# A change to a kernel

A Trainium2 kernel in raw Bass. Each change is traced through the code before it is run; then its result is given, and at the end why.

## The inputs

From the reference program:

~~~python
D_MODEL = 2048
BATCH = 1
SEQ = 256
DEPTH = 1
CHUNK = 64
D_MIX = D_MODEL
D_LRU = D_MIX // 2
D_POOL = D_MIX - D_LRU
LRU_HEADS = 16
LRU_HEAD_DIM = D_LRU // LRU_HEADS
CONV_WIDTH = 4
LRU_C = 8.0
POOL_WINDOWS = (2, 4, 8, 16)
POOL_GROUPS = len(POOL_WINDOWS)
POOL_GROUP_DIM = D_POOL // POOL_GROUPS
D_FF = ((8 * D_MODEL + 3 * 256 - 1) // (3 * 256)) * 256
N_MOD = 6
EPS = 1e-6
RET_HEADS = 4
RET_HEAD_DIM = 256
RET_WIDTH = RET_HEADS * RET_HEAD_DIM
RET_CHUNK = 128
RET_ROPE_THETA = 10000.0
MOBA_HEADS = 8
MOBA_HEAD_DIM = 128
MOBA_WIDTH = MOBA_HEADS * MOBA_HEAD_DIM
MOBA_BLOCK = 256
MOBA_TOPK = 3
MOBA_Q_CHUNK = 64
ROPE_THETA = 500000.0
ROT_DIM = MOBA_HEAD_DIM // 4
D_FF_2 = 5632
CONV_WIDTH_2 = 3
IN_SIZES = (RET_WIDTH, RET_WIDTH, RET_WIDTH, RET_WIDTH,
            MOBA_WIDTH, MOBA_WIDTH, MOBA_WIDTH,
            D_MODEL, D_MODEL)
IN_TOTAL = sum(IN_SIZES)
_drawn_inputs = setup_inputs
def setup_inputs(seed=0):
    out = dict(first_inputs(seed))
    for name, value in second_inputs(seed + 1).items():
        if name != "x":
            out[name + "_2"] = value
    return out
def setup_inputs(seed=0):
    import zlib
    import numpy as np
    out = dict(_drawn_inputs(seed))
    spreads = {}
    factors = {'g_norm_mix': 3.073,
     'b_conv': 3.804,
     'b_rg_a': 8.0,
     'b_rg_i': 8.0,
     'g_norm_ffn': 3.075,
     'ret_norm_w_2': 3.356,
     'conv_b_2': 8.0}
    for name, (base, spread) in spreads.items():
        noise = np.random.default_rng([zlib.crc32(name.encode()), seed]).standard_normal(out[name].shape)
        drawn = base * np.exp(spread * noise) if base else spread * noise
        out[name] = __import__('jax').numpy.asarray(drawn.astype(out[name].dtype))
    for name, factor in factors.items():
        out[name] = (out[name] * factor).astype(out[name].dtype)
    return out
~~~

## The kernel

This version passes the check below. Parts that the changes do not touch are left out, as marked.

~~~python
from contextlib import ExitStack
import concourse.bass as bass
import concourse.mybir as mybir
import numpy as np
F32 = mybir.dt.float32
F32R = mybir.dt.float32r
ACT = mybir.ActivationFunctionType
ALU = mybir.AluOpType
AX = mybir.AxisListType
P = 128
T = 256
D = 2048
DB = D // P
SLAB = 256
CHUNKS = 4
KT = DB // CHUNKS
RAW = 8
RING = 4
EPS = 1e-6
# ... lines 20 to 32 left out
CONV_2 = 3
BIG = 3.0e38
IN_SLABS = (2 * D_LRU + D_LRU) // SLAB
OUT_SLABS = D // SLAB
# ... lines 37 to 39 left out
ADA_FIRST = 4
ADA_RING = 8
RIDE_RING = 5
def _rides():
    at = {S: ([0, 1, 2, 3], []) for S in range(5)}
    at.update({5: ([0, 1, 2, 3], [3]), 6: ([0, 1, 2, 3], [1, 2, 3])})
    for S in range(7, 13):
        at[S] = ([0, 1, 2] if (S - 7) % 3 < 2 else [0, 1, 2, 3], [2, 3])
    for S in range(13, 19):
        at[S] = ([0, 1, 2, 3], [3] if (S - 7) % 3 < 2 else [2, 3])
    for S in range(20, 30):
        at[S] = ([0, 1, 2] if S % 5 < 4 else [0, 1, 2, 3], [])
# ... lines 52 to 54 left out
RIDE_SLABS = RIDE_AT[-1][0] + 1
# ... lines 56 to 58 left out
    first = (part - ADA_FIRST) * DB
# ... lines 60 to 62 left out
    done = {"vector": ADA_FIRST * DB, "tensor": 0}
# ... lines 64 to 72 left out
V_SLABS = [*range(8, 12), *range(20, 24)]
# ... lines 74 to 86 left out
        self.base, self.done = 0, 0
# ... lines 88 to 91 left out
        self.outer, self.per = self.base + self.done, per
        self.base, self.done = self.outer + i * per, 0
    def leave(self, turns):
        assert self.done == self.per, (self.done, self.per)
        self.base, self.done = self.outer + turns * self.per, 0
def build(nc, dram, out):
    ctx = ExitStack()
    def at(name, shape, offset, dt=F32):
        return nc.alloc_sbuf_tensor_at(name, shape, dt, offset=offset)
# ... lines 101 to 107 left out
    H_AT = place(DB * 2 * T * 4)
    h_s = at("h_s", [P, DB, 2, T], H_AT, F32R)
    MID = place(DB * 2 * T * 4)
    x_t = at("x_t", [P, DB, T], place(DB * T * 4))
    low = at("low", [P, 2, 2, T], place(2 * 2 * T * 4))
# ... lines 113 to 117 left out
    ident = at("ident", [P, P], place(P * 4))
    ones = at("ones", [P, P], place(P * 4))
    gain = at("gain", [P, DB], place(DB * 4))
# ... lines 121 to 134 left out
    RSTD = place(1024)
    rstd = at("rstd", [P, T], RSTD)
    F = place(0)
    mid_s = at("mid_s", [P, DB, 2, T], MID, F32R)
# ... lines 139 to 152 left out
    PAD = CONV - 1
# ... lines 154 to 156 left out
    WPAD = 16
# ... lines 158 to 165 left out
    rope_m = at("rope_m", [ROT, 2, T], F + 34816)
    decay = at("decay", [P, RET_HEADS, T], F + 36864)
    cmask = at("cmask", [P, 3 * P], F + 40960)
    prob = at("prob", [P, 2, 3 * P], F + 42496)
# ... lines 170 to 175 stand in the diff
    assert F + 49504 <= nc.sbuf_usable_end, (F + 49504, nc.sbuf_usable_end)
    def col(name, k=0, n=1):
        a = PARAMS[name][0] + k
        return par[:, a:a + n]
    ps = ctx.enter_context(nc.psum_tensor("ps", [P, 2, 2, 512], F32))
    pm = [ctx.enter_context(nc.psum_tensor(f"pm{k}", [P, 512], F32)) for k in range(4)]
    def sem(name):
        return ctx.enter_context(nc.semaphore(name))
# ... lines 184 to 188 left out
    evacuated = sem("evacuated")
# ... lines 190 to 193 left out
    ident_loaded = sem("ident_loaded")
# ... lines 195 to 201 left out
    row_copied = sem("row_copied")
    row_turned = sem("row_turned")
    mod_ready = sem("mod_ready")
# ... lines 205 to 210 stand in the diff
    norm_t = sem("norm_t")
    norm_hi = sem("norm_hi")
    h_ready = sem("h_ready")
# ... lines 214 to 260 left out
    dve_step = sem("dve_step")
    S_IN = 0
    S_OUT = S_IN + IN_SLABS
    S_FFN = S_OUT + OUT_SLABS
    FFN_SPAN = sum(2 * n + OUT_SLABS for n in FFN_GROUPS)
    S_IN2 = S_FFN + FFN_SPAN
    S_MERGE = S_IN2 + IN2_SLABS
    S_OUT2 = S_MERGE + OUT_SLABS
    S_FFN2 = S_OUT2 + OUT_SLABS
# ... lines 270 to 273 left out
        S, pairs = first, 0
# ... lines 275 to 279 left out
        for first in (S_FFN, S_FFN2):
# ... lines 281 to 288 left out
        def load(pair, c, src, kt=KT):
# ... lines 290 to 371 left out
    def _(pe):
        def slab(S, s, acts, kt=KT, guard=None, tok=False, rides=False):
            if not (isinstance(S, int) and S < 2):
                pe.wait_ge(evacuated, evac_count_of(S) - 1)
            for c in range(CHUNKS):
                if guard is not None:
                    guard(c)
                multiply(CHUNKS * S + c, c, s, acts, c * kt, kt, c == 0, c == CHUNKS - 1, tok)
                if rides:
                    multiply_rides(S, c)
        def multiply(G, slot, s, acts, k0, kt, first, last, tok=False):
            pe.wait_ge(lo_ready, G + 1)
            for k in range(kt):
                start, stop = first and k == 0, last and k == kt - 1
                for b in range(2):
                    if tok:
                        pe.matmul(ps[:, s, b, :], acts[:, k0 + k, 0, b * P:(b + 1) * P],
                                  split[:, slot, k, :, :].rearrange("p h n -> p (h n)"), start=start, stop=False)
                        mm = pe.matmul(ps[:, s, b, 0:SLAB], acts[:, k0 + k, 1, b * P:(b + 1) * P],
                                       split[:, slot, k, 0, :], start=False, stop=stop)
                    else:
                        pe.matmul(ps[:, s, b, :], split[:, slot, k, 0, b * P:(b + 1) * P],
                                  acts[:, k0 + k, :, :].rearrange("p h t -> p (h t)"), start=start, stop=False)
                        mm = pe.matmul(ps[:, s, b, 0:T], split[:, slot, k, 1, b * P:(b + 1) * P],
                                       acts[:, k0 + k, 0, :], start=False, stop=stop)
            mm.then_inc(chunk_used, 1)
        offset = [0]
        def evac_count_of(S):
            return S + offset[0]
        def turn_ada(part, parity, added):
            pe.wait_ge(ada_added, added)
            for j in range(8):
                mm = pe.matmul(pm[3][:, 8 * parity + j:8 * parity + j + 1], acc[:, parity, j * P:(j + 1) * P],
                               ones[:, 0:1], start=True, stop=True)
            mm.then_inc(ada_turned, 1)
# ... lines 407 to 411 left out
        def multiply_rides(S, c):
            for piece, at in enumerate(RIDE_AT):
                if at == (S, c, "tensor"):
                    part, slot = ADA_FIRST + piece // DB, piece % RIDE_RING
                    first = piece == _pieces(part, "tensor")[0]
# ... lines 417 to 419 left out
                    for j in range(2):
                        mm = pe.matmul(pm[j][0:1, :], c_act[:, piece % DB:piece % DB + 1], ride[:, slot, j * 512:(j + 1) * 512],
                                       start=first, stop=False)
                    mm.then_inc(ada_multiplied, 1)
            for part in RIDE_PARTS:
                if (TURN_AT[part], 1) == (S, c):
# ... lines 426 to 428 left out
                    for j in range(2):
                        mm = pe.matmul(pm[j][0:1, :], ones[:, 0:1], acc[:, part % 2, j * 512:(j + 1) * 512],
                                       start=not _pieces(part, "tensor"), stop=True)
# ... lines 432 to 441 stand in the diff
        pe.wait_ge(c_ready, 1)
        for part in range(ADA_FIRST):
            if part == 0:
                sum_squares(0)
# ... lines 446 to 448 left out
        def gates(q):
# ... lines 450 to 454 left out
            for b in range(2):
                blk = 2 * q + b
                pe.matmul(pm[b][:, 0:T], rg_a[:, blk, :], xc[:, blk, :], start=True, stop=True)
                mm = pe.matmul(pm[b][:, T:2 * T], rg_i[:, blk, :], xc[:, blk, :], start=True, stop=True)
            mm.then_inc(gates_mm, 1)
        def pool_product(g):
# ... lines 461 to 463 left out
            for b in range(2):
                for k in range(2):
                    mm = pe.matmul(pm[2][:, b * T:(b + 1) * T], w_pool[:, g, k, b * P:(b + 1) * P],
                                   val[:, g % 2, k, :], start=(k == 0), stop=(k == 1))
            mm.then_inc(pool_mm, 1)
# ... lines 469 to 474 left out
        def mixed(c):
            pe.wait_ge(pool_ready if c < 2 else y_ready, 2 * (c % 2 + 1))
# ... lines 477 to 490 stand in the diff
                def hidden(c):
                    pe.wait_ge(mid_ready, (first == S_FFN2) * (FB // 2) + pairs + -(-kt * (c + 1) // 2))
                slab(down, 0, mid_s, kt, guard=hidden)
                slab(down + 1, 1, mid_s, kt)
# ... lines 495 to 503 stand in the diff
                pe.wait_ge(tables_loaded, 16 * 5)
            if j >= 1:
                pe.wait_ge(rotated, j)
            pe.matmul(pm[0][0:ROT, :], perm[:, :], qk_m[0:ROT, 2 * (j % 4):2 * (j % 4) + 2, j // 4, :],
# ... lines 508 to 515 left out
        def moba_turn(h):
# ... lines 517 to 519 left out
            pe.wait_ge(ident_loaded, 16)
            for j in range(3):
                mm = pe.transpose(pm[2][:, j * P:(j + 1) * P], prob[:, h % 2, j * P:(j + 1) * P], ident[:, :])
            mm.then_inc(turned, 1)
# ... lines 524 to 531 left out
        def ret_score(h):
# ... lines 533 to 537 left out
            for k in range(2):
                mm = pe.matmul(pm[0][:, T:3 * P], qk_r[:, h, 1, k, P:T], qk_r[:, h, 0, k, P:T],
                               start=(k == 0), stop=(k == 1))
            mm.then_inc(ret_scores, 1)
        def ret_out(h):
# ... lines 543 to 546 left out
            for e in range(2):
                c0 = h * RET_DIM + e * P
                pe.matmul(pm[1][:, e * T:(e + 1) * T], v_r[:, 0, c0:c0 + P], prob[:, h % 2, 0:T], start=True, stop=False)
                mm = pe.matmul(pm[1][:, e * T + P:(e + 1) * T], v_r[:, 1, c0:c0 + P], prob[:, h % 2, T:3 * P],
                               start=False, stop=True)
            mm.then_inc(ret_mm, 1)
        def ret_sum(h):
            pe.wait_ge(ret_squared, h + 1)
            if h >= 1:
                pe.wait_ge(ret_var, h)
# ... lines 557 to 563 stand in the diff
                moba_out(q - 15)
            if 0 <= q - 14 < 8:
                moba_turn(q - 14)
# ... lines 567 to 576 left out
        with pe.Fori(0, OUT_SLABS) as m:
            for s, acts in ((0, o_r), (1, o_m)):
                pe.wait_ge(evacuated, m * 2 + S_MERGE + s - 1)
                for c in range(2):
                    multiply(m * CHUNKS + CHUNKS * S_MERGE + 2 * s + c, 2 * s + c, s, acts, c * KT, KT, c == 0, c == 1)
        offset[0] = OUT_SLABS
        def merged(c):
            pe.wait_ge(merged_ready, 2 * (c + 1))
        for q in range(2):
            slab(S_OUT2 + q, q, h_s, guard=merged if q == 0 else None)
# ... lines 587 to 594 stand in the diff
            G = 2 * CHUNKS * pair + CHUNKS * s + c
            act.wait_ge(raw_loaded[CHUNKS * s + c], 16 * (pair + 1))
            if not (isinstance(pair, int) and G < RING):
                act.wait_ge(chunk_used, G - RING + 1)
            act.activation(split[:, c, 0:kt, 0, :], raw[:, CHUNKS * s + c, 0:kt, :], ACT.Copy).then_inc(hi_ready, 1)
        def copy_low(E, s, used):
            act.wait_ge(chunk_used, used)
            if not (isinstance(E, int) and E < 2):
                act.wait_ge(evacuated, E - 1)
            act.activation(low[:, s, :, :], ps[:, s, :, T:2 * T], ACT.Copy).then_inc(low_copied, 1)
        offset = [0]
        def turn(pair, s, mid=None, kt_next=KT):
            for c in range(CHUNKS):
                if s == 0:
                    convert(pair, 1, c, kt_next)
                else:
                    convert(pair + 1, 0, c, kt_next)
                if mid is not None:
                    mid(c)
            S = 2 * pair + s
            copy_low(S + offset[0], s, CHUNKS * S + CHUNKS)
        def last_turn(pair, s):
            S = 2 * pair + s
            copy_low(S + offset[0], s, CHUNKS * S + CHUNKS)
        def turn_rows(S, c):
            for i, part in enumerate(RIDE_PARTS):
                if (TURN_AT[part], 1) == (S, c):
                    act.wait_ge(ada_turned, part + 1)
                    for j in range(2):
                        row = act.activation(acc[0:1, part % 2, j * 512:(j + 1) * 512], pm[j][0:1, :], ACT.Copy)
# ... lines 625 to 635 stand in the diff
                root(n)
            for b in range(DB):
                act.wait_ge(norm_t, DB * k + b + 1)
                if shift is None:
                    act.activation(h_s[:, b, 0, :], val4[:, b % 4, :], ACT.Copy).then_inc(norm_hi, 1)
                else:
                    act.activation(h_s[:, b, 0, :], val4[:, b % 4, :], ACT.Identity,
                                   bias=mod[:, shift * DB + b:shift * DB + b + 1]).then_inc(norm_hi, 1)
                if convert_first and b in (3, 7, 11):
                    convert(0, 0, (b + 1) // 4)
        act.wait_ge(params_loaded, 16)
        act.activation(c_act[:, :], col("c", 0, DB), ACT.Silu).then_inc(c_ready, 1)
        act.wait_ge(x_loaded, 16)
        for j in range(OUT_SLABS):
            if j >= 2:
                act.wait_ge(ssq_added, j - 1)
            act.activation(val[:, j % 2, :, :], x_t[:, 2 * j:2 * j + 2, :], ACT.Square).then_inc(squared, 1)
        root(0)
        act.wait_ge(lam_abs, 1)
        act.activation(lam_e[:, :], lam_p[:, :], ACT.Exp, scale=-1.0).then_inc(lam_exp, 1)
        convert(0, 0, 0)
        norm(0, 0, 0, convert_first=True)
        def sigmoids(q):
            act.wait_ge(gates_mm, q + 1)
            for b in range(2):
                blk = 2 * q + b
                act.activation(gate_r[:, blk, :], pm[b][:, 0:T], ACT.Sigmoid, bias=col("b_rg_a", blk))
                last = act.activation(gate_i[:, blk, :], pm[b][:, T:2 * T], ACT.Sigmoid, bias=col("b_rg_i", blk))
            last.then_inc(gates_read, 1)
        def lru_decay(half):
# ... lines 666 to 671 left out
            for blk in range(4 * half, 4 * half + 4):
                last = act.activation(gate_r[:, blk, :], gate_r[:, blk, :], ACT.Exp, scale=lam_8[:, blk:blk + 1])
            last.then_inc(decays, 1)
        def first_mid(q):
            def mid(c):
                turn_rows(S_IN + q, c)
                if c == 0 and 2 <= q <= 5:
                    sigmoids(q - 2)
                if c == 2 and q in (5, 6):
                    lru_decay(q - 5)
                if c == 0 and q in (7, 8):
                    half = q - 7
                    act.wait_ge(mult_sq, half + 1)
                    act.activation(lru_t[:, 4 * half:4 * half + 4, :], lru_t[:, 4 * half:4 * half + 4, :], ACT.Sqrt)\
                       .then_inc(mult_ready, 1)
                if c == 1 and 6 <= q <= 9:
                    pool_high(q - 6)
                if c == 0 and q >= 9:
                    gelu(q - 9)
                if c == 2 and q >= 9:
                    y_high(q - 9)
            return mid
        def gelu(j):
            act.wait_ge(evacuated, 8 + j + 1)
            act.activation(val[:, j % 2, :, :], val[:, j % 2, :, :], ACT.Gelu_apprx_tanh).then_inc(gelu_ready, 1)
        def y_high(j):
            act.wait_ge(y_full, j + 1)
            act.activation(mid_s[:, LB + 2 * j:LB + 2 * j + 2, 0, :], xc[:, 2 * j:2 * j + 2, :], ACT.Copy).then_inc(y_hi, 1)
        def pool_high(g):
# ... lines 701 to 703 left out
            for b in range(2):
                ins = act.activation(mid_s[:, 2 * g + b, 0, :], pm[2][:, b * T:(b + 1) * T], ACT.Copy,
                                     scale=col("ls_pool", 2 * g + b))
            ins.then_inc(pool_hi, 1)
# ... lines 708 to 715 left out
        def ffn(first, n_sq):
            for g, gu, n, down, kt, pairs in groups(first):
                def hidden_pair(i, kt_next=KT, mid=None):
                    pair = i + gu // 2
                    turn(pair, 0, mid=mid and (lambda c: mid(2 * i, c)))
                    if first == S_FFN:
                        act.wait_ge(evacuated, pair * 2 + 1)
                        act.activation(val[:, 0, :, :], val[:, 0, :, :], ACT.Silu).then_inc(act_done, 1)
                    else:
                        act.wait_ge(val_ready, i + (pairs + 1))
                        act.activation(conv_o[:, 0, :, :], conv_o[:, 0, :, :], ACT.Silu).then_inc(act_done, 1)
                    turn(pair, 1, mid=mid and (lambda c: mid(2 * i + 1, c)), kt_next=kt_next)
                done = 0
                if first == S_FFN and g == 0:
# ... lines 730 to 735 stand in the diff
                last_group = g == len(FFN_GROUPS) - 1
                if not last_group:
                    with act.Fori(0, OUT_SLABS // 2) as i:
                        turn(i + down // 2, 0)
                        turn(i + down // 2, 1)
                else:
                    for q in range(OUT_SLABS):
                        if q < OUT_SLABS - 1:
                            turn((down + q) // 2, q % 2, kt_next=kt)
                        elif down + q + 1 < S_END:
# ... lines 746 to 757 stand in the diff
                           accum_out=s_sum[:, 0:1])
            act.activation(prob[:, h % 2, P:3 * P], prob[:, h % 2, P:3 * P], ACT.Exp, bias=s_neg[:, 1:2], scale=MOBA_DIM ** -0.5,
                           accum_out=s_sum[:, 1:2]).then_inc(exped, 1)
        def moba_copy(h):
# ... lines 762 to 764 left out
            act.activation(prob_t[:, :], pm[2][:, 0:3 * P], ACT.Copy).then_inc(prob_copied, 1)
        def moba_high(h):
            act.wait_ge(moba_mm, h + 1)
            act.activation(o_m[:, h, 0, :], pm[3][:, 0:T], ACT.Copy).then_inc(moba_hi, 1)
        def ret_square(h):
            act.wait_ge(ret_mm, h + 1)
            act.wait_ge(act_done, FB // 2 + min(2 * h + 1, 4) + max(2 * h - 3, 0))
            act.activation(val[:, 0, :, :].rearrange("p b t -> p (b t)"), pm[1][:, :], ACT.Square).then_inc(ret_squared, 1)
        def ret_root(h):
            act.wait_ge(ret_var, h + 1)
            act.activation(rstd[:, :], rstd[:, :], ACT.Sqrt).then_inc(ret_std, 1)
        def ret_high(h):
            act.wait_ge(ret_full, h + 1)
# ... lines 778 to 783 stand in the diff
                    moba_copy(q - 15)
                if c == 0 and 0 <= q - 16 < 8:
                    moba_high(q - 16)
                if 25 <= q <= 31 and q % 2 == 1 and c == 0:
                    ret_square((q - 25) // 2)
                if 26 <= q <= 32 and q % 2 == 0 and c == 0:
                    ret_root((q - 26) // 2)
                if 26 <= q <= 32 and q % 2 == 0 and c == 3:
                    ret_high((q - 26) // 2)
            return mid
        for q in range(IN2_SLABS):
# ... lines 795 to 799 left out
            if q >= 28:
                k = q - 28
                sg, j = (sig_r, k) if k < 8 else (sig_m, k - 8)
                act.wait_ge(evacuated, S_IN2 + q + 1)
                act.activation(sg[:, 2 * j:2 * j + 2, :], val[:, q % 2, :, :], ACT.Sigmoid).then_inc(act_done, 1)
        for m in range(OUT_SLABS):
            pair, s = (S_MERGE + m) // 2, m % 2
# ... lines 807 to 813 left out
            copy_low(S_MERGE + 2 * m + 1, 1, CHUNKS * (S_MERGE + m) + 4)
            act.wait_ge(merged_t, m + 1)
            act.activation(h_s[:, 2 * m:2 * m + 2, 0, :], val[:, 0, :, :], ACT.Copy).then_inc(merged_hi, 1)
# ... lines 817 to 826 stand in the diff
        def own(ins):
            ins.then_inc(dve_step, 1)
            dve.wait_ge(dve_step, steps.next())
        def convert(pair, s, c, kt=KT):
            G = 2 * CHUNKS * pair + CHUNKS * s + c
# ... lines 832 to 843 stand in the diff
                else:
# ... lines 845 to 851 stand in the diff
            if first:
                if part >= ADA_FIRST + 2:
                    dve.wait_ge(row_turned, 16 * (part - 1 - ADA_FIRST))
                elif part >= 2:
                    dve.wait_ge(ada_turned, part - 1)
                dve.tensor_scalar(sums, piece, c_act[:, k:k + 1], None, ALU.mult).then_inc(ada_added, 1)
            else:
                dve.wait_ge(ada_added, added - 1)
                dve.scalar_tensor_tensor(out=sums, in0=piece, scalar=c_act[:, k:k + 1], in1=sums,
                                         op0=ALU.mult, op1=ALU.add).then_inc(ada_added, 1)
# ... lines 862 to 865 left out
        def finish_rows(S):
            for i, part in enumerate(RIDE_PARTS):
                if TURN_AT[part] + 1 == S:
                    dve.wait_ge(row_turned, 16 * (i + 1))
                    dve.tensor_tensor(mod[:, part * 8:part * 8 + 8], mod[:, part * 8:part * 8 + 8],
                                      col("b_ada", part * 8, 8), ALU.add).then_inc(mod_ready, 1)
# ... lines 872 to 879 left out
        def finish_ada(part, parity):
            dve.wait_ge(ada_turned, part + 1)
            a = PARAMS["b_ada"][0]
            dve.tensor_tensor(mod[:, part * 8:part * 8 + 8], pm[3][:, 8 * parity:8 * parity + 8],
                              par[:, part * 8 + a:part * 8 + a + 8], ALU.add).then_inc(mod_ready, 1)
        def add_squares(n, j):
            dve.wait_ge(squared, OUT_SLABS * n + j + 1)
            if j == 0:
                dve.tensor_copy(ssq[:, :, :], val[:, 0, :, :]).then_inc(ssq_added, 1)
# ... lines 889 to 897 stand in the diff
            if n > 0:
                inv_rms(n)
            def lo(b):
                dve.wait_ge(norm_hi, DB * k + b + 1)
                if shift is None:
                    dve.tensor_tensor(h_s[:, b, 1, :], val4[:, b % 4, :], h_s[:, b, 0, :].bitcast(F32), ALU.subtract)\
                       .then_inc(h_ready, 1)
                else:
                    dve.scalar_tensor_tensor(out=h_s[:, b, 1, :], in0=val4[:, b % 4, :],
                                             scalar=mod[:, shift * DB + b:shift * DB + b + 1],
                                             in1=h_s[:, b, 0, :].bitcast(F32), op0=ALU.add, op1=ALU.subtract)\
                       .then_inc(h_ready, 1)
            for b in range(DB):
                if b >= 4:
                    dve.wait_ge(h_ready, DB * k + b - 3)
                dve.scalar_tensor_tensor(out=val4[:, b % 4, :], in0=x_t[:, b, :], scalar=gain[:, b:b + 1],
                                         in1=rstd[:, :], op0=ALU.mult, op1=ALU.mult).then_inc(norm_t, 1)
                if b >= 1:
                    lo(b - 1)
                if convert_first and b in (4, 8, 12):
                    convert(0, 0, b // 4)
            lo(DB - 1)
            dve.wait_ge(h_ready, DB * (k + 1))
        def residual(S, gate, k, dst_val):
            for b in range(2):
                xs = x_t[:, 2 * k + b, :]
                if gate is None:
                    ins = dve.tensor_tensor(xs, xs, dst_val[:, b, :], ALU.add)
                else:
                    ins = dve.scalar_tensor_tensor(out=xs, in0=dst_val[:, b, :],
# ... lines 928 to 954 left out
        own(dve.scalar_tensor_tensor(out=lam_p[:, :], in0=lam_p[:, :], scalar=1.0, in1=lam_z[:, :],
                                     op0=ALU.add, op1=ALU.mult))
        own(dve.tensor_scalar(lam_e[:, :], lam, 0.0, None, ALU.min))
        own(dve.scalar_tensor_tensor(out=lam_z[:, :], in0=lam_p[:, :], scalar=-2.0, in1=lam_e[:, :],
                                     op0=ALU.mult, op1=ALU.add))
# ... lines 960 to 973 left out
        norm(0, 0, 0, convert_first=True)
# ... lines 975 to 1012 left out
        def y_low(j):
            dve.wait_ge(y_hi, j + 1)
            dve.tensor_tensor(mid_s[:, LB + 2 * j:LB + 2 * j + 2, 1, :], xc[:, 2 * j:2 * j + 2, :],
                              mid_s[:, LB + 2 * j:LB + 2 * j + 2, 0, :].bitcast(F32), ALU.subtract).then_inc(y_ready, 1)
# ... lines 1017 to 1034 left out
        def pool_low(g):
            dve.wait_ge(pool_hi, g + 1)
            for b in range(2):
                ins = dve.scalar_tensor_tensor(out=mid_s[:, 2 * g + b, 1, :], in0=pm[2][:, b * T:(b + 1) * T],
                                               scalar=col("ls_pool", 2 * g + b), in1=mid_s[:, 2 * g + b, 0, :].bitcast(F32),
                                               op0=ALU.mult, op1=ALU.subtract)
            ins.then_inc(pool_ready, 1)
        def first_mid(q):
            def mid(c):
                add_rides(S_IN + q, c)
                if c == 0 and q in (6, 7):
                    multiplier(q - 6)
                if c == 2 and q in (6, 7):
                    input_gate(q - 6)
                if c == 1 and q in (8, 9):
                    recurrence(q - 8)
                if c == 1 and 6 <= q <= 9:
                    pool_low(q - 6)
                if c == 1 and q >= 9:
                    gated(q - 9)
                if c == 3 and q >= 9:
                    y_low(q - 9)
# ... lines 1057 to 1059 left out
        for q in range(IN_SLABS):
            if q < 4:
                dst = xr_pad[:, 2 * q:2 * q + 2, PAD:]
            elif q < 8:
                dst = pool_x[:, :, WPAD:]
            else:
                dst = val[:, q % 2, :, :]
            turn(q // 2, q % 2, dst, mid=first_mid(q))
            if q < 4:
                conv(q)
# ... lines 1070 to 1078 stand in the diff
            if last:
                both(0)
                evacuate(2 * pair + s + offset[0], s, val[:, s, :, :])
            else:
# ... lines 1083 to 1088 stand in the diff
                if c == 0 and q == 0:
                    y_low(3)
                add_rides(S_OUT + q, c)
            return mid
# ... lines 1093 to 1099 left out
        def conv_2(s, i):
            base = s * FB
            for j in range(CONV_2):
                tap = CONV_2 - 1 - j
                for b in range(2):
# ... lines 1105 to 1107 left out
                    dst = conv_o[:, s, b, :]
                    if j == 0:
                        bias = par[:, bass.ds(k + PARAMS["conv_b_2"][0], 1)]
                        ins = dve.tensor_scalar(dst, src, w, bias, ALU.mult, ALU.add)
                    else:
                        ins = dve.scalar_tensor_tensor(out=dst, in0=src, scalar=w, in1=dst, op0=ALU.mult, op1=ALU.add)
# ... lines 1114 to 1120 stand in the diff
                    pair = i + gu // 2
                    h = i + h0
                    if first == S_FFN:
                        turn(pair, 0, val[:, 0, :, :], mid=mid and (lambda c: mid(2 * i, c)))
# ... lines 1125 to 1133 stand in the diff
                    hid = (lambda part: mid_s[:, 2 * i:2 * i + 2, part, :]) if isinstance(i, int) else \
                        (lambda part: mid_s[:, bass.ds(i * 2, 2), part, :])
                    dve.tensor_tensor(hid(0), a, b, ALU.mult)
                    own(dve.tensor_tensor(b, a, b, ALU.mult))
                    dve.tensor_tensor(hid(1), b, hid(0).bitcast(F32), ALU.subtract).then_inc(mid_ready, 1)
                act_before = 0 if first == S_FFN else 4 + 16
                done = 0
                if first == S_FFN and g == 0:
                    done = (RIDE_SLABS + 2 - S_FFN) // 2
                    for i in range(done):
# ... lines 1144 to 1150 stand in the diff
                steps.leave(n - 1 - done)
                hidden_pair(n - 1, kt)
                if g == 0 and gate is not None:
                    dve.wait_ge(mod_ready, ADA_PARTS)
                if g < len(FFN_GROUPS) - 1:
                    with dve.Fori(0, OUT_SLABS // 2) as i:
                        for s in range(2):
                            turn(i + down // 2, s, val[:, s, :, :])
                            for b in range(2):
# ... lines 1160 to 1163 left out
                                else:
                                    dve.scalar_tensor_tensor(out=xs, in0=val[:, s, b, :],
                                                             scalar=mod[:, bass.ds(k + gate * DB, 1)],
                                                             in1=xs, op0=ALU.mult, op1=ALU.add)
                else:
# ... lines 1169 to 1187 stand in the diff
            cos = rope_m[:, 0:1, :].to_broadcast([ROT, 2, T])
            sin = rope_m[:, 1:2, :].to_broadcast([ROT, 2, T])
            t = val[0:ROT, 0, :, :]
            own(dve.tensor_tensor(t, pm[0][0:ROT, :].rearrange("p (b t) -> p b t", b=2), sin, ALU.mult))
            own(dve.tensor_tensor(xs, xs, cos, ALU.mult))
            dve.tensor_tensor(xs, xs, t, ALU.add).then_inc(rotated, 1)
# ... lines 1194 to 1218 left out
        def ret_decay(h):
# ... lines 1220 to 1225 left out
            dve.tensor_tensor(prob[:, h % 2, T:3 * P], pm[0][:, T:3 * P], decay[:, h, 0:P], ALU.mult).then_inc(ret_decayed, 1)
        def ret_variance(h):
            dve.wait_ge(ret_summed, h + 1)
            dve.tensor_scalar(rstd[:, :], pm[2][:, 0:T], 1.0 / RET_DIM, EPS, ALU.mult, ALU.add).then_inc(ret_var, 1)
# ... lines 1230 to 1232 left out
        def ret_gate(h):
# ... lines 1234 to 1236 left out
            for b in range(2):
                ins = dve.scalar_tensor_tensor(out=val[:, 0, b, :], in0=val[:, 0, b, :], scalar=col("ret_norm_w_2", 2 * h + b),
                                               in1=g_r[:, 2 * h + b, :], op0=ALU.mult, op1=ALU.mult)
            ins.then_inc(ret_full, 1)
        def ret_low(h):
            dve.wait_ge(ret_hi, h + 1)
            dve.tensor_tensor(o_r[:, 2 * h:2 * h + 2, 1, :], val[:, 0, :, :],
                              o_r[:, 2 * h:2 * h + 2, 0, :].bitcast(F32), ALU.subtract).then_inc(ret_ready, 1)
# ... lines 1245 to 1250 stand in the diff
                    moba_max(q - 13)
                if c == 2 and 0 <= q - 13 < 8:
                    moba_softmax(q - 13)
                if c == 1 and 0 <= q - 16 < 8:
                    moba_low(q - 16)
                if 24 <= q <= 30 and q % 2 == 0 and c == 0:
                    ret_decay((q - 24) // 2)
                if 26 <= q <= 32 and q % 2 == 0:
                    h = (q - 26) // 2
                    if c == 0:
                        ret_variance(h)
                    if c == 1:
                        ret_inverse(h)
                    if c == 2:
                        ret_gate(h)
                    if c == 3:
                        ret_low(h)
            return mid
        for q in range(IN2_SLABS):
            if q < 8:
                dst = qk_m[:, 2 * (q % 4):2 * (q % 4) + 2, q // 4, :]
            elif q < 12:
                dst = v_m[:, :, SLAB * (q - 8):SLAB * (q - 7)]
            elif q < 20:
                dst = qk_r[:, (q - 12) % 4, (q - 12) // 4, :, :]
            elif q < 24:
                dst = v_r[:, :, SLAB * (q - 20):SLAB * (q - 19)]
            elif q < 28:
                dst = g_r[:, 2 * (q - 24):2 * (q - 24) + 2, :]
            else:
# ... lines 1281 to 1287 stand in the diff
                dve.nop().then_inc(qkv_stored, 1)
        for m in range(OUT_SLABS):
            pair, s = (S_MERGE + m) // 2, m % 2
# ... lines 1291 to 1303 left out
            own(dve.tensor_tensor(val[:, 1, :, :], val[:, 1, :, :], sig_m[:, 2 * m:2 * m + 2, :], ALU.mult))
            dve.tensor_tensor(val[:, 0, :, :], val[:, 0, :, :], val[:, 1, :, :], ALU.add).then_inc(merged_t, 1)
            dve.wait_ge(merged_hi, m + 1)
            dve.tensor_tensor(h_s[:, 2 * m:2 * m + 2, 1, :], val[:, 0, :, :],
# ... lines 1308 to 1320 stand in the diff
    ctx.close()
def chunked(w, kt=KT, order=None):
    k, n = w.shape
# ... lines 1324 to 1370 left out
        at = 0
# ... lines 1372 to 1385 left out
~~~

## The check

Each version is built for the chip and then run in the instruction-level simulator with its race detector on. The run must end, and the outputs must be finite and agree with the reference within bounds. A version can fail by a data race, a semaphore race, a deadlock, NaN or inf, wrong values, a read of memory that it has not written, or a refusal by the build. The simulator fills memory that was never written with NaN and refuses most reads of bytes that still belong to an earlier tile.

## Change 1, to the kernel above

~~~diff
--- before.py
+++ after.py
@@ -170,6 +170,10 @@
     prob_t = at("prob_t", [P, 3 * P], F + 45568)
     perm = at("perm", [ROT, ROT], F + 47104)
     PAD_2 = CONV_2 - 1
+    sq_gf = at("sq_gf", [P, 2, 2, T], F + 16384)
+    ssq_gf = at("ssq_gf", [P, 2, T], F + 20480)
+    rstd_h = at("rstd_h", [P, T], F + 47360)
+    rstd_col = at("rstd_col", [P, 2], F + 48384)
     up_pad = at("up_pad", [P, 2, 2, PAD_2 + T], F)
     conv_o = at("conv_o", [P, 2, 2, T], F + 4352)
     out_t = at("out_t", [P, DB, T], MID)
@@ -205,6 +209,10 @@
     squared = sem("squared")
     x_updated = sem("x_updated")
     ssq_added = sem("ssq_added")
+    gf_squared = sem("gf_squared")
+    gf_added = sem("gf_added")
+    rstd_ready = sem("rstd_ready")
+    rstd_turned = sem("rstd_turned")
     ssq_summed = sem("ssq_summed")
     var_ready = sem("var_ready")
     std_ready = sem("std_ready")
@@ -432,10 +440,16 @@
                     mm.then_inc(ada_turned, 1)
         def sum_squares(n):
             pe.wait_ge(ssq_added, OUT_SLABS * (n + 1))
+            if n == 2:
+                pe.wait_ge(gf_added, OUT_SLABS)
+                pe.matmul(pm[2][:, T:2 * T], ones[:, :], ssq_gf[:, 0, :], start=True, stop=False)
+                pe.matmul(pm[2][:, T:2 * T], ones[:, :], ssq_gf[:, 1, :], start=False, stop=True)
             pe.matmul(pm[2][:, 0:T], ones[:, :], ssq[:, 0, :], start=True, stop=False)
             pe.matmul(pm[2][:, 0:T], ones[:, :], ssq[:, 1, :], start=False, stop=True).then_inc(ssq_summed, 1)
-        def normed(k):
+        def normed(k, n=None):
             def guard(c):
+                if n is not None and c == 2:
+                    sum_squares(n)
                 pe.wait_ge(h_ready, DB * k + KT * (c + 1))
             return guard
         pe.wait_ge(constants, 1)
@@ -477,14 +491,15 @@
         for q in range(OUT_SLABS):
             slab(S_OUT + q, q % 2, mid_s, guard=mixed if q == 0 else None, rides=True)
         sum_squares(1)
-        def ffn(first, k_h, n_sq):
+        def ffn(first, k_h, n_sq, h_s, mid_s, n_in=None):
             for g, gu, n, down, kt, pairs in groups(first):
                 done = 0
                 if g == 0:
                     done = (RIDE_SLABS + 2 - S_FFN) // 2 if first == S_FFN else 1
                     for i in range(done):
                         for s in range(2):
-                            slab(gu + 2 * i + s, s, h_s, guard=normed(k_h) if i + s == 0 else None, rides=first == S_FFN)
+                            slab(gu + 2 * i + s, s, h_s, guard=normed(k_h, n_in) if i + s == 0 else None,
+                                 rides=first == S_FFN)
                 with pe.Fori(done, n) as i:
                     slab(i * 2 + gu, 0, h_s)
                     slab(i * 2 + gu + 1, 1, h_s)
@@ -495,9 +510,9 @@
                 with pe.Fori(1, OUT_SLABS // 2) as i:
                     slab(i * 2 + down, 0, mid_s, kt)
                     slab(i * 2 + down + 1, 1, mid_s, kt)
-            sum_squares(n_sq)
-        ffn(S_FFN, 1, 2)
-        sum_squares(3)
+            if first == S_FFN2:
+                sum_squares(n_sq)
+        ffn(S_FFN, 1, 2, h_s, mid_s)
         def swap(j):
             pe.wait_ge(qkv_stored, j + 1)
             if j == 0:
@@ -557,7 +572,13 @@
             pe.matmul(pm[2][:, 0:T], ones[:, :], val[:, 0, 0, :], start=True, stop=False)
             pe.matmul(pm[2][:, 0:T], ones[:, :], val[:, 0, 1, :], start=False, stop=True).then_inc(ret_summed, 1)
         for q in range(IN2_SLABS):
-            slab(S_IN2 + q, q % 2, h_s, guard=normed(2) if q == 0 else None, tok=q in V_SLABS)
+            slab(S_IN2 + q, q % 2, h_s, guard=normed(2, 2) if q == 0 else None, tok=q in V_SLABS)
+            if q == 2:
+                pe.wait_ge(rstd_ready, 1)
+                pe.wait_ge(ident_loaded, 16)
+                for b in range(2):
+                    mm = pe.matmul(pm[3][:, b:b + 1], rstd_h[:, b * P:(b + 1) * P], ident[:, 0:1], start=True, stop=True)
+                mm.then_inc(rstd_turned, 1)
             if 1 <= q <= 8:
                 swap(q - 1)
             if 0 <= q - 15 < 8:
@@ -587,8 +608,7 @@
         with pe.Fori(1, OUT_SLABS // 2) as i:
             slab(i * 2 + S_OUT2, 0, h_s)
             slab(i * 2 + S_OUT2 + 1, 1, h_s)
-        sum_squares(4)
-        ffn(S_FFN2, 3, 5)
+        ffn(S_FFN2, 3, 4, mid_s, h_s, n_in=3)
     @block.scalar
     def _(act):
         def convert(pair, s, c, kt=KT):
@@ -625,11 +645,22 @@
                     row.then_inc(row_copied, 1)
                     act.wait_ge(row_copied, i + 1)
                     act.dma_start(mod[:, part * 8:(part + 1) * 8], acc[0:1, part % 2, :]).then_inc(row_turned, 16)
-        def square(n, j):
+        def square(n, j, pre=None):
             act.wait_ge(x_updated, OUT_SLABS * (n - 1) + j + 1)
+            if pre is not None:
+                k_h, dst, gains = pre
+                for b in range(2 * j, 2 * j + 2):
+                    act.activation(dst[:, b, 0, :], x_t[:, b, :], ACT.Copy, scale=gains[:, b:b + 1]).then_inc(norm_hi, 1)
+                if k_h == 2:
+                    for b in range(2):
+                        sq = act.activation(sq_gf[:, j % 2, b, :], x_t[:, 2 * j + b, :], ACT.Square,
+                                            scale=col("g_norm_final", 2 * j + b))
+                    sq.then_inc(gf_squared, 1)
             act.activation(val[:, j % 2, :, :], x_t[:, 2 * j:2 * j + 2, :], ACT.Square).then_inc(squared, 1)
         def root(n):
             act.wait_ge(var_ready, n + 1)
+            if n == 2:
+                act.activation(rstd_h[:, :], rstd_h[:, :], ACT.Sqrt)
             act.activation(rstd[:, :], rstd[:, :], ACT.Sqrt).then_inc(std_ready, 1)
         def norm(n, k, shift, convert_first=False):
             if n > 0:
@@ -730,6 +761,9 @@
                     done = (RIDE_SLABS + 2 - S_FFN) // 2
                     for i in range(done):
                         hidden_pair(i, mid=lambda slab, c: turn_rows(S_FFN + slab, c))
+                elif g == 0:
+                    done = 1
+                    hidden_pair(0, mid=lambda slab, c: root(3) if (slab, c) == (0, 2) else None)
                 with act.Fori(done, n - 1) as i:
                     hidden_pair(i)
                 hidden_pair(n - 1, kt)
@@ -746,12 +780,8 @@
                             turn((down + q) // 2, q % 2)
                         else:
                             last_turn((down + q) // 2, q % 2)
-                        square(n_sq, q)
+                        square(n_sq, q, (2, h_s, gain) if first == S_FFN else None)
         ffn(S_FFN, 2)
-        root(2)
-        for q in range(OUT_SLABS):
-            square(3, q)
-        norm(3, 2, None)
         def moba_exp(h):
             act.wait_ge(maxed, h + 1)
             act.activation(prob[:, h % 2, 0:P], prob[:, h % 2, 0:P], ACT.Exp, bias=s_neg[:, 0:1], scale=MOBA_DIM ** -0.5,
@@ -778,6 +808,8 @@
             act.activation(o_r[:, 2 * h:2 * h + 2, 0, :], val[:, 0, :, :], ACT.Copy).then_inc(ret_hi, 1)
         def second_mid(q):
             def mid(c):
+                if q == 0 and c == 2:
+                    root(2)
                 if c == 1 and 0 <= q - 13 < 8:
                     moba_exp(q - 13)
                 if c == 0 and 0 <= q - 15 < 8:
@@ -817,10 +849,9 @@
         offset[0] = OUT_SLABS
         for q in range(OUT_SLABS):
             turn((S_OUT2 + q) // 2, q % 2)
-            square(4, q)
-        norm(4, 3, None)
-        ffn(S_FFN2, 5)
-        root(5)
+            square(3, q, (3, mid_s, col("ffn_norm_w_2", 0, DB)))
+        ffn(S_FFN2, 4)
+        root(4)
     @block.vector
     def _(dve):
         steps = Steps()
@@ -832,12 +863,22 @@
             dve.wait_ge(hi_ready, G + 1)
             dve.tensor_tensor(split[:, c, 0:kt, 1, :], raw[:, CHUNKS * s + c, 0:kt, :],
                               split[:, c, 0:kt, 0, :].bitcast(F32), ALU.subtract).then_inc(lo_ready, 1)
-        def evacuate(E, s, dst):
+        def evacuate(E, s, dst, scale=None):
             dve.wait_ge(low_copied, E + 1)
-            dve.tensor_tensor(dst, ps[:, s, :, 0:T], low[:, s, :, :], ALU.add).then_inc(evacuated, 1)
+            both = low[:, s, :, :]
+            if scale is None:
+                ins = dve.tensor_tensor(dst, ps[:, s, :, 0:T], both, ALU.add)
+            else:
+                own(dve.tensor_tensor(both, ps[:, s, :, 0:T], both, ALU.add))
+                if scale == "columns":
+                    for b in range(2):
+                        ins = dve.tensor_scalar(dst[:, b, :], both[:, b, :], rstd_col[:, b:b + 1], None, ALU.mult)
+                else:
+                    ins = dve.tensor_tensor(dst, both, scale[:, :].unsqueeze(1).to_broadcast([P, 2, T]), ALU.mult)
+            ins.then_inc(evacuated, 1)
             dve.wait_ge(evacuated, E + 1)
         offset = [0]
-        def turn(pair, s, dst, mid=None, kt_next=KT):
+        def turn(pair, s, dst, mid=None, kt_next=KT, scale=None):
             for c in range(CHUNKS):
                 if s == 0:
                     convert(pair, 1, c, kt_next)
@@ -845,7 +886,7 @@
                     convert(pair + 1, 0, c, kt_next)
                 if mid is not None:
                     mid(c)
-            evacuate(2 * pair + s + offset[0], s, dst)
+            evacuate(2 * pair + s + offset[0], s, dst, scale)
         def add_ada(part, k, first, piece, loaded, times, added):
             sums = acc[:, part % 2, :]
             dve.wait_ge(loaded, 16 * times)
@@ -889,9 +930,17 @@
             else:
                 dve.wait_ge(ssq_added, OUT_SLABS * n + j)
                 dve.tensor_tensor(ssq[:, :, :], ssq[:, :, :], val[:, j % 2, :, :], ALU.add).then_inc(ssq_added, 1)
+        def variance(n):
+            dve.wait_ge(ssq_summed, n + 1)
+            var = dve.tensor_scalar(rstd[:, :], pm[2][:, 0:T], 1.0 / D, EPS, ALU.mult, ALU.add)
+            if n == 2:
+                dve.tensor_scalar(rstd_h[:, :], pm[2][:, T:2 * T], 1.0 / D, None, ALU.mult)
+                own(var)
+                var = dve.scalar_tensor_tensor(out=rstd_h[:, :], in0=rstd[:, :], scalar=EPS, in1=rstd_h[:, :],
+                                               op0=ALU.mult, op1=ALU.add)
+            var.then_inc(var_ready, 1)
         def inv_rms(n):
-            dve.wait_ge(ssq_summed, n + 1)
-            dve.tensor_scalar(rstd[:, :], pm[2][:, 0:T], 1.0 / D, EPS, ALU.mult, ALU.add).then_inc(var_ready, 1)
+            variance(n)
             dve.wait_ge(std_ready, n + 1)
             own(dve.reciprocal(rstd[:, :], rstd[:, :]))
         def norm(n, k, shift, convert_first=False):
@@ -1070,9 +1119,26 @@
             elif q < 8:
                 windows(q - 4)
         gated(3)
-        def residual_turn(S, k, gate, n_norm, pair, s, kt_next=KT, mid=None, last=False):
+        def pre_low(pre, j):
+            k_h, dst, gains = pre
+            for b in range(2 * j, 2 * j + 2):
+                dve.wait_ge(norm_hi, DB * k_h + b + 1)
+                dve.scalar_tensor_tensor(out=dst[:, b, 1, :], in0=x_t[:, b, :], scalar=gains[:, b:b + 1],
+                                         in1=dst[:, b, 0, :].bitcast(F32), op0=ALU.mult, op1=ALU.subtract).then_inc(h_ready, 1)
+        def add_gf_squares(j):
+            dve.wait_ge(gf_squared, j + 1)
+            if j == 0:
+                dve.tensor_copy(ssq_gf[:, :, :], sq_gf[:, 0, :, :]).then_inc(gf_added, 1)
+            else:
+                dve.wait_ge(gf_added, j)
+                dve.tensor_tensor(ssq_gf[:, :, :], ssq_gf[:, :, :], sq_gf[:, j % 2, :, :], ALU.add).then_inc(gf_added, 1)
+        def residual_turn(S, k, gate, n_norm, pair, s, kt_next=KT, mid=None, last=False, pre=None):
             def both(c):
                 if c == 0 and k >= 1:
+                    if pre is not None:
+                        pre_low(pre, k - 1)
+                        if pre[0] == 2:
+                            add_gf_squares(k - 1)
                     add_squares(n_norm, k - 1)
                 if mid is not None:
                     mid(c)
@@ -1083,6 +1149,10 @@
                 turn(pair, s, val[:, s, :, :], mid=both, kt_next=kt_next)
             residual(S, gate, k, val[:, s]).then_inc(x_updated, 1)
             if k == OUT_SLABS - 1:
+                if pre is not None:
+                    pre_low(pre, k)
+                    if pre[0] == 2:
+                        add_gf_squares(k)
                 add_squares(n_norm, k)
         def out_mid(q):
             def mid(c):
@@ -1114,7 +1184,8 @@
                 if j < CONV_2 - 1:
                     own(ins)
             return ins
-        def ffn(first, n_sq, gate):
+        def ffn(first, n_sq, gate, mid_s=mid_s, pre=None):
+            scale = rstd if first == S_FFN2 else None
             for g, gu, n, down, kt, pairs in groups(first):
                 h0 = (first == S_FFN2) * (FB // 2) + pairs
                 def hidden_pair(i, kt_next=KT, mid=None):
@@ -1125,9 +1196,9 @@
                         turn(pair, 1, val[:, 1, :, :], mid=mid and (lambda c: mid(2 * i + 1, c)), kt_next=kt_next)
                         a, b = val[:, 0, :, :], val[:, 1, :, :]
                     else:
-                        turn(pair, 0, up_pad[:, 0, :, PAD_2:])
+                        turn(pair, 0, up_pad[:, 0, :, PAD_2:], mid=mid, scale=scale)
                         conv_2(0, i + pairs).then_inc(val_ready, 1)
-                        turn(pair, 1, up_pad[:, 1, :, PAD_2:], kt_next=kt_next)
+                        turn(pair, 1, up_pad[:, 1, :, PAD_2:], kt_next=kt_next, scale=scale)
                         own(conv_2(1, i + pairs))
                         a, b = conv_o[:, 0, :, :], conv_o[:, 1, :, :]
                     dve.wait_ge(act_done, h + 1 + act_before)
@@ -1144,7 +1215,13 @@
                         def mid(slab, c):
                             add_rides(S_FFN + slab, c)
                         hidden_pair(i, mid=mid)
-                per = 1 if first == S_FFN else 2 * (CONV_2 - 1) + 2
+                elif g == 0:
+                    def mid(c):
+                        if c == 2:
+                            inv_rms(3)
+                    done = 1
+                    hidden_pair(0, mid=mid)
+                per = 1 if first == S_FFN else 2 * (CONV_2 - 1) + 4
                 with dve.Fori(done, n - 1) as i:
                     steps.enter(i - done, per)
                     hidden_pair(i)
@@ -1169,19 +1246,13 @@
                     for q in range(OUT_SLABS):
                         end = down + q + 1 == S_END
                         residual_turn(down + q, q, gate, n_sq, (down + q) // 2, q % 2,
-                                      kt_next=kt if q < OUT_SLABS - 1 else KT, last=end)
-        ffn(S_FFN, 2, 5)
-        inv_rms(2)
-        for q in range(OUT_SLABS):
-            for b in range(2 * q, 2 * q + 2):
-                ins = dve.scalar_tensor_tensor(out=x_t[:, b, :], in0=x_t[:, b, :], scalar=col("g_norm_final", b),
-                                               in1=rstd[:, :], op0=ALU.mult, op1=ALU.mult)
-            ins.then_inc(x_updated, 1)
-            if q >= 1:
-                add_squares(3, q - 1)
-        add_squares(3, OUT_SLABS - 1)
-        own(dve.tensor_copy(gain[:, :], col("attn_norm_w_2", 0, DB)))
-        norm(3, 2, None)
+                                      kt_next=kt if q < OUT_SLABS - 1 else KT, last=end, pre=pre)
+        own(dve.tensor_tensor(gain[:, :], col("g_norm_final", 0, DB), col("attn_norm_w_2", 0, DB), ALU.mult))
+        ffn(S_FFN, 2, 5, pre=(2, h_s, gain))
+        def final_x(k):
+            for b in range(2 * k, 2 * k + 2):
+                dve.scalar_tensor_tensor(out=x_t[:, b, :], in0=x_t[:, b, :], scalar=col("g_norm_final", b),
+                                         in1=rstd[:, :], op0=ALU.mult, op1=ALU.mult)
         def rotate_m(j):
             dve.wait_ge(swapped, j + 1)
             xs = qk_m[0:ROT, 2 * (j % 4):2 * (j % 4) + 2, j // 4, :]
@@ -1245,6 +1316,18 @@
             dve.wait_ge(ret_ready, h + 1)
         def second_mid(q):
             def mid(c):
+                if q == 0 and c == 2:
+                    variance(2)
+                    dve.wait_ge(std_ready, 3)
+                    dve.reciprocal(rstd_h[:, :], rstd_h[:, :]).then_inc(rstd_ready, 1)
+                    dve.wait_ge(rstd_ready, 1)
+                if q == 1 and c == 0:
+                    own(dve.reciprocal(rstd[:, :], rstd[:, :]))
+                if 1 <= q <= 8 and c == 2:
+                    final_x(q - 1)
+                if q == 4 and c == 0:
+                    dve.wait_ge(rstd_turned, 1)
+                    own(dve.tensor_copy(rstd_col[:, :], pm[3][:, 0:2]))
                 if c == 0 and 2 <= q <= 9:
                     rotate_m(q - 2)
                 if c == 0 and 0 <= q - 13 < 8:
@@ -1281,7 +1364,7 @@
                 dst = val[:, q % 2, :, :]
             if q >= 30:
                 dve.wait_ge(act_done, FB // 2 + 4 + q - 29)
-            turn((S_IN2 + q) // 2, q % 2, dst, mid=second_mid(q))
+            turn((S_IN2 + q) // 2, q % 2, dst, mid=second_mid(q), scale="columns" if q in V_SLABS else rstd_h)
             if 12 <= q < 20:
                 rotate_r((q - 12) % 4, (q - 12) // 4).then_inc(qkv_stored, 1)
             elif q < 28:
@@ -1308,13 +1391,11 @@
                               h_s[:, 2 * m:2 * m + 2, 0, :].bitcast(F32), ALU.subtract).then_inc(merged_ready, 1)
         offset[0] = OUT_SLABS
         dve.wait_ge(merged_ready, OUT_SLABS)
+        own(dve.memset(up_pad[:, :, :, 0:PAD_2], 0.0))
         for q in range(OUT_SLABS):
-            residual_turn(S_OUT2 + q, q, None, 4, (S_OUT2 + q) // 2, q % 2)
-        own(dve.tensor_copy(gain[:, :], col("ffn_norm_w_2", 0, DB)))
-        norm(4, 3, None)
-        own(dve.memset(up_pad[:, :, :, 0:PAD_2], 0.0))
-        ffn(S_FFN2, 5, None)
-        inv_rms(5)
+            residual_turn(S_OUT2 + q, q, None, 3, (S_OUT2 + q) // 2, q % 2, pre=(3, mid_s, col("ffn_norm_w_2", 0, DB)))
+        ffn(S_FFN2, 4, None, mid_s=h_s)
+        inv_rms(4)
         for b in range(DB):
             dve.scalar_tensor_tensor(out=out_t[:, b, :], in0=x_t[:, b, :], scalar=col("final_norm_w_2", b),
                                      in1=rstd[:, :], op0=ALU.mult, op1=ALU.mult).then_inc(out_ready, 1)
~~~

### Trace

1. Hunks in order.
- SBUF: adds `sq_gf` (F+16384, 4096 B), `ssq_gf` (F+20480, 2048 B), `rstd_h` (F+47360, 1024 B), `rstd_col` (F+48384, 8 B).
- Four semaphores: `gf_squared`, `gf_added`, `rstd_ready`, `rstd_turned`.
- PE: `sum_squares(2)` also fills `pm[2][:, T:2T]`; `normed` may call `sum_squares`; `ffn` takes its buffers as arguments; q==2 turns `rstd_h` into `pm[3][:, 0:2]`.
- ACT: `square(..., pre)` writes the high parts and `sq_gf`; `root(2)` also roots `rstd_h`; roots move into mids; two norms are removed.
- DVE: `evacuate` takes a scale; new `variance`, `pre_low`, `add_gf_squares`, `final_x`; `per` goes from +2 to +4; norm indices shift; the `up_pad` memset moves earlier; `mid_s` and `h_s` swap in the second FFN.

2. Space. `perm` is 32 columns if ROT = 128//4, so it ends at F+47232, below 47360. `prob_t` ends at F+47104. `rstd_col` ends at F+48392, under the asserted F+49504. What else lies at F+47360 to F+49504 and at F+16384 to F+22528 is in left-out lines, so overlap there cannot be judged.

3. Counts of the shared semaphores. `x_updated`: norm 1 gives 8 and the FFN 16. The removed final loop would have made 24; now `S_OUT2` supplies 17..24, and `square(3, j)` waits 8*2+j+1 = 17..24. `squared` and `ssq_added` reach 24 for n=2, 32 for n=3 and 40 for n=4, matching `sum_squares` waits 24, 32, 40. `norm_hi` for k=2 runs 33..48, matching `DB * k_h + b + 1`; k=3 runs 49..64. `var_ready` and `std_ready` go 3, 4, 5 for n=2, 3, 4. These agree.

4. Can `sum_squares(2)` inside the guard deadlock? PE reaches it before chunk 2 of slab S_IN2. It needs `ssq_added` 24 and `gf_added` 8, both issued by DVE at the end of the last residual turn. DVE's and ACT's q=0, c=2 mids come after `convert(pair, 1, 2)`, which needs `chunk_used` >= G-4+1 with G = 8*pair+6, that is chunk 2 of slab 0 used. PE has therefore passed the guard already, and waits on neither root nor variance there. No cycle. The n=3 case at S_FFN2 has the same shape.

5. Does ACT overwrite `sq_gf[:, j % 2]` too early? `square(2, j)` waits for x_updated 8+j+1, which DVE raises after `add_gf_squares(j - 1)`. That call contains `dve.wait_ge(gf_added, j - 1)`, so sum j-2 has finished. That wait closes it.

6. Does `pre_low` read `x_t` just written by DVE's residual? It waits on `norm_hi`, which ACT raises only after `act.wait_ge(x_updated, ...)`. The order passes through ACT. `h_s` is rewritten only after a last-group down slab was evacuated, and PE issued every up slab before that. `gain` is replaced under `own(...)` before ACT reads it.

7. `evacuate` with scale: `own(dve.tensor_tensor(both, ...))` finishes before the scaling reads `both`. ACT refills `low[:, s]` for E+2 only after `evacuated` reaches E+1, that is after evacuation E. In the Fori body the owns are 2*(CONV_2-1) = 4 in `conv_2`, one for `own(conv_2(1, ...))`, one for `b`, two for the scaled evacuations: 8 = 4+4 = `per`. The count holds.

8. The math of `rstd_h`. The folded factor is 1/sqrt(mean(gf²x²) + EPS*(mean(x²)+EPS)). `rstd` holds mean(x²)+EPS, `rstd_h` holds the gf mean, and the last instruction forms `rstd*EPS + rstd_h`. This is right. The turn gives out[m] = `rstd_h[0, b*P+m]`, per token, and `ident[:, 0:1]` selects row 0; the V slabs have tokens on partitions, so `rstd_col[:, b:b+1]` fits.

9. Ordering inside `variance(2)`. The DVE stream is:
 - `var = dve.tensor_scalar(rstd[:, :], pm[2][:, 0:T], ...)`
 - `dve.tensor_scalar(rstd_h[:, :], pm[2][:, T:2 * T], ...)`
 - `own(var)`
 - `dve.scalar_tensor_tensor(out=rstd_h, in0=rstd, ..., in1=rstd_h, ...)`.

 Which instruction does the wait cover? `own` does `ins.then_inc(dve_step, 1)` on its argument, and `ins` is the first instruction. With `dve_step` at N before, the write of `rstd` raises it to N+1 and `dve.wait_ge(dve_step, N+1)` passes then. The write of `rstd_h`, issued second, raises no semaphore at all. The third instruction reads and overwrites `rstd_h` right behind it.

10. Does anything else order that pair? No wait between them concerns the second instruction. Compare `dve.tensor_tensor(hid(0), ...)` followed by `own(dve.tensor_tensor(b, ...))`: there the increment sits on the later instruction, so the earlier write is covered too. Here it sits on the earlier. The Trainium skill's Vector engine page states that the pipeline drain does not make a same-engine read-after-write safe, and measured stale tails with no semaphore between consecutive ops. The wait is a sequencer instruction and not an intervening engine op, and its condition may already hold when the second write is in flight. So bytes of `rstd_h` are read with nothing ordering them after their write. The path is taken on every run, at q == 0, c == 2.

11. Remaining places. ACT's two Sqrts: `std_ready` is on the later, and DVE waits for 3. `rstd_h` reciprocal: `rstd_ready` is waited by DVE and PE. `rstd` reciprocal is under `own`. `pm[3]` is read by DVE at q=4 after `rstd_turned`; moba's product uses it only around q=16. `final_x` writes `x_t` with no increment, but the next `x_t` access is many owned steps later. In the second FFN, `inv_rms(3)` runs at c==2, before the first scaled evacuation, and `out_t` over `mid_s` is written only after `inv_rms(4)`.

12. Weighing. Counts, math and cross-engine waits hold on the printed lines. One fault stands: `own(var)` waits for the `rstd` write and leaves the `rstd_h` write unordered with its reader. It is met on every schedule, and should be reported by the race detector before any value is compared. The forecast is a data race on `rstd_h`.

Verdict before the run: it fails with a data race (chance of passing: 10 in 100).

### Result

The version failed with a data race.

~~~text
RaceCondition: Single-core race (core 0)
READ(rstd_h_109) without proper synchronization with prior op WRITE(rstd_h_109) which is DVE instruction #987, but this READ is only synchronized with DVE instructions through #986.
Prior Instruction I-15991 : DVE TensorScalarPtr out=[dt.float32@rstd_h_109_set:[[256, 128], [1, 256]]] in=[dt.float32@pm2_set+256:[[512, 128], [1, 256]], 0.00048828125] op0=AluOpType.mult reverse0=False op1=AluOpType.bypass reverse1=False apply_transpose=False is_tensor_scalar_addr=False is_scalar_tensor_tensor=False is_tensor_tensor_scan=False negate_second_output=False 
Current Instruction I-15993 : DVE TensorScalarPtr wait:S[dve_step]>=83 out=[dt.float32@rstd_h_109_set:[[256, 128], [1, 256]]] in=[dt.float32@rstd_74_set:[[256, 128], [1, 256]], 0.000001, dt.float32@rstd_h_109_set:[[256, 128], [1, 256]]] op0=AluOpType.mult reverse0=False op1=AluOpType.add reverse1=False apply_transpose=False is_tensor_scalar_addr=False is_scalar_tensor_tensor=True is_tensor_tensor_scan=False negate_second_output=False  update:S[var_ready]++1
~~~

## Trying a fix

Steps 9 and 10 found it. WRITE #987 is I-15991, the multiply into `rstd_h`; the READ is I-15993, whose `wait:S[dve_step]>=83` is met by #986, the `rstd` write that `own(var)` marks. The increment belongs on the later of the two writes.

~~~diff
--- before.py
+++ after.py
@@ -935,6 +935,5 @@
             var = dve.tensor_scalar(rstd[:, :], pm[2][:, 0:T], 1.0 / D, EPS, ALU.mult, ALU.add)
             if n == 2:
-                dve.tensor_scalar(rstd_h[:, :], pm[2][:, T:2 * T], 1.0 / D, None, ALU.mult)
-                own(var)
+                own(dve.tensor_scalar(rstd_h[:, :], pm[2][:, T:2 * T], 1.0 / D, None, ALU.mult))
                 var = dve.scalar_tensor_tensor(out=rstd_h[:, :], in0=rstd[:, :], scalar=EPS, in1=rstd_h[:, :],
                                                op0=ALU.mult, op1=ALU.add)
~~~

With the increment on the `rstd_h` write, the wait covers #987 and, as with `hid(0)` before its owned neighbour, the earlier `rstd` write too. `dve_step` still rises once here, so no later target moves. `var_ready` stays on the last instruction. The remaining risk is a second fault that this race hid: most likely an overlap of `rstd_h` or `sq_gf` with a left-out buffer. The other printed counts and waits hold, so passing is likelier. Chance of passing: 77 in 100.

The patched version passed the check.

The run confirms the cause: with the increment on the `rstd_h` write the race is gone and the check ends without another fault; the patched version was not run on a chip. This is a cure: one wait as before, no part of the change given up. The printed lines show no second place to mend. The forecast's overlap of `rstd_h` or `sq_gf` was a guess at left-out lines, and the pass did not bear it out.

## Why change 1 failed

An increment placed on a Vector compute instruction tells a waiter about that instruction and the earlier ones of its queue, not about one issued after it. That a wait is needed here rests on the Trainium skill's Vector engine page: the drain does not make a same-engine read-after-write safe. Before the change the variance in `inv_rms` was a single write, of `rstd`, and that write carried `var_ready` itself. A chip run of the failing version could read stale `rstd_h`; it was not run.

The trace in hindsight. Step 9 decided it: it asked which instruction the wait covers. Step 10's contrast with the `hid(0)` pair holds and already points to the repair. Step 2 leaves overlap at F+16384 and F+47360 to left-out lines, and step 11's use of `pm[3]` around q=16 rests partly on them; the patched version keeps those addresses and that order, and its pass settles both for the simulator.

To carry over. When a chain on one Vector queue gains a second producer before a self-wait, check that the awaited increment sits on the last instruction whose output the reader takes, or on a later compute instruction or drain of that queue before the wait.
